# A change to a kernel

A Trainium2 kernel in Tile. Each change is traced through the code before it is run; then its result is given, and at the end why.

## The inputs

From the reference program:

~~~python
D_MODEL = 1024
BATCH = 1
SEQ = 512
DEPTH = 1
FOX_HEADS = 8
FOX_HEAD_DIM = 64
FOX_WIDTH = FOX_HEADS * FOX_HEAD_DIM
Q_BLOCK = 128
SSD_HEADS = 8
SSD_HEAD_DIM = 64
SSD_WIDTH = SSD_HEADS * SSD_HEAD_DIM
SSD_GROUPS = 2
SSD_STATE = 64
SSD_CONV = 4
SSD_CHUNK = 128
SSD_CONV_DIM = SSD_WIDTH + 2 * SSD_GROUPS * SSD_STATE
S5_GROUP = 16
S5_WIDTH = 512
S5_GROUPS = S5_WIDTH // S5_GROUP
S5_STATE = 64
D_FF = 2816
FFN_CONV = 3
N_BRANCH = 3
BRANCH_WIDTH = 512
ALPHA = (2 * DEPTH) ** 0.25
BETA = (8 * DEPTH) ** -0.25
LN_EPS = 1e-5
RMS_EPS = 1e-5
D_IN_PROJ = 3 * FOX_WIDTH + FOX_HEADS + SSD_WIDTH + SSD_CONV_DIM + SSD_HEADS + S5_WIDTH + N_BRANCH * D_MODEL
kernel_name = "fox_ssd_s5_gated_hybrid_deepnorm"
_first_inputs = setup_inputs
_narrow_inputs = setup_inputs
~~~

The reference program's inputs, by name, type and shape:

~~~text
x: float32 [1, 512, 1024]
w_in: float32 [1, 1024, 6416]
fox_f_bias: float32 [1, 8]
ssd_conv_w: float32 [1, 4, 768]
ssd_conv_b: float32 [1, 768]
ssd_dt_bias: float32 [1, 8]
ssd_a_log: float32 [1, 8]
ssd_d: float32 [1, 8]
ssd_norm_w: float32 [1, 512]
s5_a_re: float32 [1, 32, 64]
s5_a_im: float32 [1, 32, 64]
s5_b_re: float32 [1, 32, 64, 16]
s5_b_im: float32 [1, 32, 64, 16]
s5_c_re: float32 [1, 32, 16, 64]
s5_c_im: float32 [1, 32, 16, 64]
s5_log_step: float32 [1, 32]
s5_d: float32 [1, 512]
s5_w_glu: float32 [1, 512, 512]
s5_b_glu: float32 [1, 512]
w_branch: float32 [1, 3, 512, 1024]
b_gate: float32 [1, 3, 1024]
w_out: float32 [1, 1024, 1024]
ln1_g: float32 [1, 1024]
ln1_b: float32 [1, 1024]
ffn_w_up: float32 [1, 1024, 5632]
ffn_conv_w: float32 [1, 3, 5632]
ffn_conv_b: float32 [1, 5632]
ffn_w_down: float32 [1, 2816, 1024]
ln2_g: float32 [1, 1024]
ln2_b: float32 [1, 1024]
~~~

## The kernel

This version passes the check below. Parts that the changes do not touch are left out, as marked.

~~~python
from contextlib import ExitStack
import numpy as np
import concourse.bass as bass
import concourse.tile as tile
from concourse import mybir
from concourse._compat import with_exitstack
F32 = mybir.dt.float32
F32R = mybir.dt.float32r
I32 = mybir.dt.int32
AF = mybir.ActivationFunctionType
ALU = mybir.AluOpType
AX = mybir.AxisListType
P = 128
L = 512
D = 1024
KT = D // P
NB = L // P
H = 8
DFF = 2816
NF = DFF // P
ALPHA = 2.0 ** 0.25
EPS = 1e-5
BIG = 1e30
GELU_C = 0.7978845608028654
LOG1P = [2.0 / 1, 2.0 / 3, 2.0 / 5, 2.0 / 7, 2.0 / 9, 2.0 / 11, 2.0 / 13, 2.0 / 15]
TWO_PI_HI = 6.28125
TWO_PI_MID = 0.0019340515136718750
TWO_PI_LO = 1.2556659146e-06
INV_TWO_PI = 0.15915494309189535
MAGIC = 12582912.0
PI_SAFE = 3.1415925
EXP_LO, EXP_HI = -87.0, 88.0
LOG2E = 1.4426950408889634
LN2_HI, LN2_LO = 0.693359375, -2.12194440e-4
EXP_C = [1.0, 1.0, 1 / 2, 1 / 6, 1 / 24, 1 / 120, 1 / 720, 1 / 5040]
COLS = {}
_c = 0
for _n, _w in [("b_gate", 24), ("ssd_w", 24), ("ssd_b", 6), ("norm_w", 4), ("b_glu", 4),
               ("ln1_g", 8), ("ln1_b", 8), ("ffn_w", 132), ("ffn_b", 44),
               ("a_re", 32), ("a_im", 32), ("log_step", 32), ("sgn", 2), ("a_log", 8), ("ssd_d", 8)]:
    COLS[_n] = (_c, _c + _w)
    _c += _w
NCOLS = _c
NSLOT = 60
AHEAD = 3
ORDER = ("xbc0 xbc1 xbc2 xbc3 xbc4 z xbc5 v qk0 qk1 qk2 qk3".split() + ["g"] * 8 + ["glu0", "glu1"] + ["g"] * 16)
DNLAG = 2
class Stream:
    def __init__(self, tc, raw, ring, ahead, plan, slots, keep):
        self.tc, self.nc, self.raw, self.ring, self.ahead = tc, tc.nc, raw, ring, ahead
        self.slots, self.keep = slots, keep
        self.plan, self.out, self.made, self.used = plan, [], 0, 0
    def prefetch(self, n):
        nc = self.nc
        while self.made < min(n, len(self.plan)):
            key, src = self.plan[self.made]
            w = self.raw.tile([P, 1024], F32, name="wraw", tag="wraw")
            if self.made:
                nc.sync.dma_start(out=w, in_=src)
            else:
                hi = self.ring.tile([P, 1024], F32R, name="whi", tag="whi")
                lo = self.ring.tile([P, 1024], F32R, name="wlo", tag="wlo")
                for hf in range(2):
                    h_ = slice(hf * 512, (hf + 1) * 512)
                    nc.sync.dma_start(out=w[:, h_], in_=src[:, h_])
                    nc.scalar.activation(hi[:, h_], w[:, h_], AF.Copy)
                    nc.vector.tensor_tensor(out=lo[:, h_], in0=w[:, h_], in1=hi[:, h_].bitcast(F32), op=ALU.subtract)
                    if not hf:
                        self.between()
                r = (hi, lo)
            if key in self.keep:
                r = []
                for hf in range(2):
                    hi, lo = (self.slots.tile([P, 512], F32R, name="wk" + c_, tag="s2") for c_ in "hl")
                    ws = w[:, hf * 512:(hf + 1) * 512]
                    nc.scalar.activation(hi, ws, AF.Copy)
                    nc.vector.tensor_tensor(out=lo, in0=ws, in1=hi.bitcast(F32), op=ALU.subtract)
                    r.append((hi, lo))
            elif self.made:
                hi = self.ring.tile([P, 1024], F32R, name="whi", tag="whi")
                lo = self.ring.tile([P, 1024], F32R, name="wlo", tag="wlo")
                nc.scalar.activation(hi, w, AF.Copy)
                nc.vector.tensor_tensor(out=lo, in0=w, in1=hi.bitcast(F32), op=ALU.subtract)
                r = (hi, lo)
            self.out.append(r)
            self.made += 1
    def get(self, *key):
        assert self.plan[self.used][0] == key, (self.plan[self.used][0], key)
        self.prefetch(self.used + 1 + self.ahead)
        self.used += 1
        return self.out[self.used - 1]
@with_exitstack
def hybrid_trunk_kernel(ctx: ExitStack, tc: tile.TileContext, a, out):
    nc = tc.nc
    pe, dve, act, pool, sp = nc.tensor, nc.vector, nc.scalar, nc.gpsimd, nc.sync
    const = ctx.enter_context(tc.tile_pool(name="const", bufs=1))
    rawp = ctx.enter_context(tc.tile_pool(name="rawp", bufs=2))
    ringp = ctx.enter_context(tc.tile_pool(name="ringp", bufs=4))
    accp = ctx.enter_context(tc.tile_pool(name="accp", bufs=4, space=bass.MemoryType.PSUM))
    psp = ctx.enter_context(tc.tile_pool(name="psp", bufs=4, space=bass.MemoryType.PSUM))
    tiny = ctx.enter_context(tc.tile_pool(name="tiny", bufs=1))
    xpool = ctx.enter_context(tc.tile_pool(name="xpool", bufs=4))
    half = ctx.enter_context(tc.tile_pool(name="half", bufs=NSLOT))
    def acc(shape=(P, 512)):
        return accp.tile(list(shape), F32, name="acc", tag="acc")
    def ps(shape=(P, 512)):
        return psp.tile(list(shape), F32, name="ps", tag="ps")
    def s2(shape, dt=F32, name="s2"):
        return half.tile(list(shape), dt, name=name, tag="s2")
    def pair(name):
        return s2([P, L], F32R, name=name + "h"), s2([P, L], F32R, name=name + "l")
    def x_tiles(name):
        t = [tuple(xpool.tile([P, 4, L], F32R, name=name + c_, tag="x8") for c_ in "hl") for _ in range(2)]
        return t, [(t[k // 4][0][:, k % 4, :], t[k // 4][1][:, k % 4, :]) for k in range(KT)]
    def small(shape, name, dt=F32):
        return const.tile(list(shape), dt, name=name, tag=name)
    def tmp(shape, name, bufs=2):
        return tiny.tile(list(shape), F32, name=name, tag=name, bufs=bufs)
    def tt(o, x, y, op, eng=None):
        (eng or dve).tensor_tensor(out=o, in0=x, in1=y, op=op)
    def ts(o, x, s1, op0, s2_=None, op1=None, eng=None):
        if op1 is None:
            (eng or dve).tensor_scalar(out=o, in0=x, scalar1=s1, scalar2=None, op0=op0)
        else:
            (eng or dve).tensor_scalar(out=o, in0=x, scalar1=s1, scalar2=s2_, op0=op0, op1=op1)
    def stt(o, x, s, y, op0, op1):
        dve.scalar_tensor_tensor(out=o, in0=x, scalar=s, in1=y, op0=op0, op1=op1)
    def split(hi, lo, x, scale=None):
        if scale is None:
            act.activation(hi, x, AF.Copy)
            tt(lo, x, hi.bitcast(F32), ALU.subtract)
        else:
            act.activation(hi, x, AF.Copy, scale=scale)
            stt(lo, x, scale, hi.bitcast(F32), ALU.mult, ALU.subtract)
    def mm3(o, w, x, first, last):
        pe.matmul(o, w[0], x[0], start=first, stop=False)
        pe.matmul(o, w[0], x[1], start=False, stop=False)
        pe.matmul(o, w[1], x[0], start=False, stop=last)
    def col(n, i, j=None):
        c0 = COLS[n][0]
        return cols[:, c0 + i:c0 + (i + 1 if j is None else j)]
    def last1(x):
        return x.rearrange("p (a o) -> p a o", o=1)
    plan = [(("u", j), a["w_u"][j]) for j in range(4)]
    gates = [(r, j) for j in range(KT) for r in range(3)]
    def tiles_of(tok, gi):
        n_, j = tok.rstrip("0123456789"), int(tok.lstrip("abcdefghijklmnopqrstuvwxyz") or 0)
        if n_ in ("z", "v"):
            return [((n_, i), a["w_" + n_][i]) for i in range(4)]
        if n_ == "g":
            r, j = gates[gi]
            return [(("gate", r, j), a["w_gate"][8 * r + j])]
        return [((c_, j), a["w_" + c_][j]) for c_ in (n_ if n_ == "qk" else [n_])]
    gi = 0
    for tok in ORDER:
        plan += tiles_of(tok, gi)
        gi += tok == "g"
    assert gi == len(gates)
    plan += [(("br", r, i), a["w_branch"][r, i]) for i in range(4) for r in range(3)]
    plan += [(("out", k), a["w_out"][k]) for k in range(KT)]
# ... lines 161 to 165 left out
    NR = 4
    keep = {("out", k) for k in range(KT)}
    plan += [(("dn", 1, i), a["w_dn"][1, i]) for i in range(NF // 2 - NR)]
    W = Stream(tc, rawp, ringp, AHEAD, plan, half, keep)
# ... lines 170 to 173 left out
    def load_x(k):
        xraw[k] = s2([P, L], name="xraw")
        sp.dma_start(out=xraw[k], in_=a["xT"][k])
# ... lines 177 to 181 left out
    with tc.high_priority():
        load_x(0)
        sp.dma_start(out=fdw, in_=a["w_fd"])
        split(xp[0][0], xp[0][1], xraw[0])
        split(fd[:, :, 0:16], fd[:, :, 16:32], fdw)
    def second_x():
        load_x(1)
        split(xp[1][0], xp[1][1], xraw[1])
    W.between = second_x
    W.prefetch(1)
    load_x(2)
    split(xp[2][0], xp[2][1], xraw[2])
    W.prefetch(2)
    load_x(3)
# ... lines 196 to 199 left out
    def gemm_T(wid, consume):
        wh, wl = W.get(*wid)
        o = acc()
        for k in range(KT):
            s = slice(k * P, (k + 1) * P)
            mm3(o, (wh[:, s], wl[:, s]), xp[k], k == 0, k == KT - 1)
            if k == 3:
                yield
        with tc.high_priority():
            consume(o)
        yield
    def gemm_N(nm, consume):
        o = [acc() for _ in range(NB)]
        for k in range(KT):
            if k % 2 == 0:
                wh, wl = W.get(nm, k // 2)
            s = slice((k % 2) * 512, (k % 2 + 1) * 512)
            for b in range(NB):
                t = slice(b * P, (b + 1) * P)
                xh, xl = xp[k][0][:, t], xp[k][1][:, t]
# ... lines 220 to 224 left out
        with tc.high_priority():
            for b in range(NB):
                consume(b, o[b])
        yield
    def fill_first():
        fps = ps([32, L])
        o = [acc() for _ in range(4)]
        for i in range(4):
            W.ahead = 1 if i < 2 else AHEAD
            wh, wl = W.get("u", i)
            for kk in range(2):
                k = 2 * i + kk
                if k + 3 < KT:
                    split(xp[k + 3][0], xp[k + 3][1], xraw[k + 3])
                if k + 4 < KT:
                    load_x(k + 4)
# ... lines 241 to 262 left out
    V = {}
# ... lines 264 to 269 left out
    def fd_task():
        fd_y = V.pop("fd_y")
        y_ps = ps([P, 4, 16])
        for b in range(NB):
            pe.matmul(y_ps[:, b, :], fd_y[:, b * P:(b + 1) * P], fdc[:, 3:19], start=True, stop=True)
        S64 = [P, 64]
        yk = tmp(S64, "fdyk", 1)
        dve.tensor_copy(yk, y_ps.rearrange("p a b -> p (a b)"))
        e_, s_, s2_, p_ = (tmp(S64, "fd" + c_, 1) for c_ in "espq")
        stt(e_, yk, -1.0, yk, ALU.mult, ALU.max)
        act.activation(e_, e_, AF.Exp, scale=-1.0)
        wd = small([P, 16], "wd")
        dve.memset(wd[:, 0:8], -1.0)
        act.activation(wd[:, 8:16], col("a_log", 0, 8), AF.Exp)
        ts(wd[:, 8:16], wd[:, 8:16], -1.0, ALU.mult)
        yield 1
        ts(s_, e_, 2.0, ALU.add)
        dve.reciprocal(s_, s_)
        tt(s_, s_, e_, ALU.mult)
        tt(s2_, s_, s_, ALU.mult)
        ts(p_, s2_, LOG1P[7], ALU.mult)
        for c_ in (6, 5, 4, 3, 2, 1):
            stt(p_, p_, LOG1P[c_], s2_, ALU.add, ALU.mult)
        stt(p_, p_, LOG1P[0], s_, ALU.add, ALU.mult)
        stt(spl.rearrange("p a b -> p (a b)"), yk, 0.0, p_, ALU.max, ALU.add)
        ld = small([P, 4, 16], "ld")
        tt(ld, spl, wd.rearrange("p (o a) -> p o a", o=1).to_broadcast([P, 4, 16]), ALU.mult)
        yield 1
        ld_ps = ps([16, L])
        for b in range(NB):
            pe.transpose(ld_ps[:, b * P:(b + 1) * P], ld[:, b, :], ident)
        ones = small([16, P], "ones")
        dve.memset(ones, 1.0)
        cum = s2([16, L], name="cum")
        init = None
        for b in range(NB):
            s = slice(b * P, (b + 1) * P)
            if b:
                init = tmp([16, 1], "cini", 4)
                tt(init, cum[:, b * P - 1:b * P], fdc[0:16, 2:3], ALU.mult)
            dve.tensor_tensor_scan(out=cum[:, s], data0=ones, data1=ld_ps[:, s],
                                   initial=init if b else 0.0, op0=ALU.mult, op1=ALU.add)
        yield 1
        sp.dma_start(out=drc, in_=cum)
        ct_ps = ps([P, 4, 16])
        for b in range(NB):
            pe.transpose(ct_ps[:, b, :], cum[:, b * P:(b + 1) * P], ident[0:16, 0:16])
        dve.tensor_copy(cumt, ct_ps)
        ts(hbg, col("b_glu", 0, 4), 0.5, ALU.mult)
        ts(hb_gate, col("b_gate", 0, 24), 0.5, ALU.mult)
        V["cum"] = True
        yield 1
    G32 = [P, 32]
    SC = {}
    drg = tc.dram_tile([240, 4 * P], F32, name="drg")
    sg_neg, sg_pos = col("sgn", 0), col("sgn", 1)
    def exp_acc(o, x):
        k, r, p, keep = (tmp(G32, "ex" + c_, 1) for c_ in "krpm")
        ki = tiny.tile(G32, I32, name="exi", tag="exi", bufs=1)
# ... lines 329 to 342 left out
    def cmul(orr, oi, ar, ai, br, bi, shape, eng):
        t_ = s2([P, 4] + list(shape[1:]))
        t1, t2, t3, t4 = (t_[:, i] for i in range(4))
        tt(t1, ar, br, ALU.mult, eng)
        tt(t2, ai, bi, ALU.mult, eng)
        tt(t3, ar, bi, ALU.mult, eng)
        tt(t4, ai, br, ALU.mult, eng)
        tt(orr, t1, t2, ALU.subtract, eng)
        tt(oi, t3, t4, ALU.add, eng)
    raw = {}
    def s5_load():
        for n in ("b1", "b2", "c1", "c2"):
            raw[n] = s2([P, 32, 16], name="s5" + n)
            sp.dma_start(out=raw[n], in_=a["s5_" + n])
        SC["dsk"] = dsk = s2([P, 4, P], name="s5dsk")
        sp.dma_start(out=dsk[96:128], in_=a["s5_dskip"])
        zer = s2([112, 4 * P], name="zer")
        pool.memset(zer, 0.0)
        sp.dma_start(out=drg[128:240, :], in_=zer)
        yield 1
    def s5_const():
# ... lines 364 to 366 left out
        are, aim = col("a_re", 0, 32), col("a_im", 0, 32)
# ... lines 368 to 402 left out
        def bc(x, n):
            return x.to_broadcast([P, 32, n])
        bb1, bb2 = s2([P, 32, 16], name="s5bb1"), s2([P, 32, 16], name="s5bb2")
        krb, kib = bc(last1(q_["kr"]), 16), bc(last1(q_["ki"]), 16)
        b1, b2, c1, c2 = (raw[n] for n in ("b1", "b2", "c1", "c2"))
        ts(b2, b2, sg_neg, ALU.mult, eng=pool)
        ts(c1, c1, sg_pos, ALU.mult, eng=pool)
        ts(c2, c2, -1.0, ALU.mult, eng=pool)
        t1, t2 = s2([P, 32, 16]), s2([P, 32, 16])
        tt(t1, b1, krb, ALU.mult)
        tt(t2, b1, kib, ALU.mult)
        tt(bb1, b2, kib, ALU.mult)
        tt(bb2, b2, krb, ALU.mult)
        tt(bb1, bb1, t1, ALU.add)
        tt(bb2, bb2, t2, ALU.subtract)
        Tr, Ti = s2([P, 32, 9], name="s5Tr"), s2([P, 32, 9], name="s5Ti")
        dve.memset(Tr[:, :, 8:9], 1.0)
        dve.memset(Ti[:, :, 8:9], 0.0)
        dve.tensor_copy(Tr[:, :, 7], q_["ar"])
        dve.tensor_copy(Ti[:, :, 7], q_["ai"])
        yield 1
        cmul(Tr[:, :, 6], Ti[:, :, 6], Tr[:, :, 7], Ti[:, :, 7], Tr[:, :, 7], Ti[:, :, 7], G32, dve)
        for hi_, n in ((6, 2), (4, 4)):
            cmul(Tr[:, :, hi_ - n:hi_], Ti[:, :, hi_ - n:hi_],
                 Tr[:, :, hi_:hi_ + n], Ti[:, :, hi_:hi_ + n],
                 bc(Tr[:, :, hi_:hi_ + 1], n), bc(Ti[:, :, hi_:hi_ + 1], n), [P, 32, n], dve)
        SC.update(Tr=Tr, Ti=Ti, bb1=bb1, bb2=bb2, c1=c1, c2=c2, rho=q_["rho"])
        yield 1
        ur, ui = q_["cs"], q_["sn"]
        def square():
            nonlocal ur, ui
            vr, vi = tmp(G32, "s5ur", 3), tmp(G32, "s5ui", 3)
            cmul(vr, vi, ur, ui, ur, ui, G32, pool)
            ur, ui = vr, vi
        ph = []
        for _ in range(3):
            square()
        for m in range(2):
            f_ = s2([P, 2, 32, 8], name="s5f")
            fr, fi = f_[:, 0], f_[:, 1]
            pool.memset(fr[:, :, 0:1], 1.0)
            pool.memset(fi[:, :, 0:1], 0.0)
            pool.tensor_copy(fr[:, :, 1], ur)
            pool.tensor_copy(fi[:, :, 1], ui)
            for n in (2, 4):
                square()
                cmul(fr[:, :, n:2 * n], fi[:, :, n:2 * n], fr[:, :, 0:n], fi[:, :, 0:n],
                     bc(last1(ur), n), bc(last1(ui), n), [P, 32, n], pool)
            ts(fi, fi, sg_pos, ALU.mult, eng=pool)
            ph.append((fr, fi))
            if m == 0:
                square()
        SC["ph"] = ph
        yield 1
    s5m, s5u, s5y = {}, {}, {}
    def s5_prep(qt):
        Tr, Ti, c1, c2, dsk = (SC[n] for n in ("Tr", "Ti", "c1", "c2", "dsk"))
        gr = slice(8 * qt, 8 * qt + 8)
        SH = [P, 4, 8, 16]
        def halves(name):
            return [s2(SH, name=name) for _ in range(2)]
        def outer(o, j0, x, y, eng):
            for v_ in range(2):
                g4 = slice(8 * qt + 4 * v_, 8 * qt + 4 * v_ + 4)
                def pw(t_):
                    return t_[:, g4, j0:j0 + 8].rearrange("p a (b o) -> p a b o", o=1).to_broadcast(SH)
                def ch(m):
                    return m[:, g4].rearrange("p a (o b) -> p a o b", o=1).to_broadcast(SH)
                u1 = s2(SH)
                tt(u1, pw(Ti), ch(y), ALU.mult, eng)
                tt(o[v_], pw(Tr), ch(x), ALU.mult, eng)
                tt(o[v_], o[v_], u1, ALU.add, eng)
        im_ = halves("s5I")
        outer(im_, 1, SC["bb1"], SC["bb2"], dve)
        iv = [im_[g // 4][:, g % 4].rearrange("p s h -> p (s h)") for g in range(8)]
        yield 3
        g_ps = ps([P, 8, 16])
        for g in range(8):
            pe.matmul(g_ps[:, g, :], iv[g], c1[:, 8 * qt + g, :], start=True, stop=True)
        gsb = s2([P, 8, 16], name="s5g")
        act.copy(gsb, g_ps)
        it = []
        for v_ in range(2):
            tp = ps([P, 4, P])
            for j in range(4):
                pe.transpose(tp[:, j, :], iv[4 * v_ + j], ident)
            i_ = s2([P, 4, P], name="s5IT")
            act.copy(i_, tp)
            it += [i_[:, j] for j in range(4)]
        tt(gsb[96:128], gsb[96:128], dsk[96:128, qt].rearrange("p (a c) -> p a c", a=8), ALU.add)
        sp.dma_start(out=drg[0:128, P * qt:P * qt + P], in_=gsb.rearrange("p a c -> p (a c)"))
        (fr, fi), (hr, hi_) = SC["ph"]
        E8 = [P, 8, 8, 8]
        er, ei = s2([P, 8, 64], name="s5Er"), s2([P, 8, 64], name="s5Ei")
        ta, tb = s2(E8), s2(E8)
        def lo8(m):
            return m[:, gr].rearrange("p g (o b) -> p g o b", o=1).to_broadcast(E8)
        def hi8(m):
            return m[:, gr].rearrange("p g (a o) -> p g a o", o=1).to_broadcast(E8)
        er4, ei4 = (m.rearrange("p g (a b) -> p g a b", b=8) for m in (er, ei))
        tt(ta, hi8(hr), lo8(fr), ALU.mult, pool)
        tt(er4, hi8(hi_), lo8(fi), ALU.mult, pool)
        tt(er4, ta, er4, ALU.subtract, pool)
        tt(tb, hi8(hr), lo8(fi), ALU.mult, pool)
        tt(ei4, hi8(hi_), lo8(fr), ALU.mult, pool)
        tt(ei4, tb, ei4, ALU.add, pool)
        rho = s2([P, 8, 64], name="s5rho")
        dve.tensor_copy(rho, last1(SC["rho"][:, gr]).to_broadcast([P, 8, 64]))
        dve.memset(rho[:, :, 0:1], 0.0)
        yield 2
        mts = []
        for v_ in range(2):
            mt = s2([P, 8, 64], name="s5Mt")
            sp.dma_start(out=mt, in_=bass.AP(drg.tensor, drg.offset + P * qt + 64 * v_,
                                             [[4 * P, P], [16 * 4 * P, 8], [1, 64]]))
            mts.append(mt)
        om = halves("s5O")
        outer(om, 0, c1, c2, pool)
        yield 2
        mm_ = []
        for v_ in range(2):
            m_ = s2(SH, name="s5M")
            dve.tensor_copy(m_.rearrange("p g t h -> p t g h"), mts[v_].rearrange("p t (g h) -> p t g h", h=16))
            mm_ += [m_[:, g].rearrange("p t h -> p (t h)") for g in range(4)]
        ov = [om[g // 4][:, g % 4].rearrange("p t h -> p (t h)") for g in range(8)]
        s5m[qt] = (mm_, it, ov, er, ei, rho)
        yield 2
    def u_consume(qt, o):
        up = s2([P, 8, 64], name="up")
        act.copy(up.rearrange("p s c -> p c s"), o.rearrange("p (c s) -> p c s", s=8))
        dru = tc.dram_tile([P, 512], F32, name="dru%d" % qt)
        sp.dma_start(out=dru, in_=up.rearrange("p s c -> p (s c)"))
        s5u[qt] = dru
    def u_load(qt):
        uu = s2([P, 8, 64], name="s5U")
        src = s5u[qt].rearrange("(g h) (s c) -> s h g c", h=16, c=64)
        for s_ in range(8):
            sp.dma_start(out=uu[16 * s_:16 * s_ + 16], in_=src[s_])
        s5u[qt] = uu
    LOH, HIH = slice(0, 64), slice(64, 128)
    def s5_run(qt):
        u_load(qt)
        yield 2
        mm_, it, om, er, ei, rho = s5m.pop(qt)
        uu = s5u.pop(qt)
        v = ps([P, 8, 64])
        for g in range(8):
            pe.matmul(v[:, g, :], it[g], uu[:, g, :], start=True, stop=True)
        vs = s2([P, 8, 64], name="s5V")
        act.copy(vs[LOH], v[HIH])
        act.copy(vs[HIH], v[LOH])
        w = s2([P, 8, 64], name="s5W")
        tt(w, v, er, ALU.mult)
        tt(vs, vs, ei, ALU.mult)
        tt(w, w, vs, ALU.add)
        sc = s2([P, 512], name="s5S")
        dve.tensor_tensor_scan(out=sc, data0=rho.rearrange("p a c -> p (a c)"), data1=w.rearrange("p a c -> p (a c)"),
                               initial=0.0, op0=ALU.mult, op1=ALU.add)
        yield 2
        sw = s2([P, 512], name="s5Sw")
        act.copy(sw[LOH], sc[HIH])
        act.copy(sw[HIH], sc[LOH])
        xx = s2([P, 8, 64], name="s5X")
        dve.memset(xx[:, :, 0:1], 0.0)
        sv, swv = (m.rearrange("p (a c) -> p a c", c=64) for m in (sc, sw))
        x1_, c63 = xx[:, :, 1:64], slice(0, 63)
        tt(x1_, sv[:, :, c63], er[:, :, c63], ALU.mult)
        tt(swv[:, :, c63], swv[:, :, c63], ei[:, :, c63], ALU.mult)
        tt(x1_, x1_, swv[:, :, c63], ALU.subtract)
        yield 4
        y = ps([P, 8, 64])
        for g in range(8):
            pe.matmul(y[:, g, :], mm_[g], uu[:, g, :], start=True, stop=False)
            pe.matmul(y[:, g, :], om[g], xx[:, g, :], start=False, stop=True)
        ysb = s2([P, 8, 64], name="s5Y")
        act.copy(ysb, y)
        yield 4
        dry = tc.dram_tile([P, 512], F32, name="dry%d" % qt)
        dst = dry.rearrange("(g h) (t c) -> t h g c", h=16, c=64)
        for t in range(8):
            sp.dma_start(out=dst[7 - t], in_=ysb[16 * t:16 * t + 16])
        yield 3
        yt = s2([P, 512], name="s5yt")
        sp.dma_start(out=yt, in_=dry)
        yield 3
        g1, g2 = s2([P, 512]), s2([P, 512], name="s5g2")
        tt(g1, yt, yt, ALU.mult, pool)
        ts(g1, g1, 0.044715, ALU.mult, 1.0, ALU.add, eng=pool)
        tt(g1, g1, yt, ALU.mult, pool)
        yield 3
        act.activation(g1, g1, AF.Tanh, scale=GELU_C)
        gy = pair("gy")
        stt(g2, g1, 1.0, yt, ALU.add, ALU.mult)
        split(gy[0], gy[1], g2)
        s5y[qt] = (g2, gy)
        yield 1
    ycT = []
    def glu_unit(i):
        wh, wl = W.get("glu", i)
        for jj in range(2):
            j = 2 * i + jj
            o = acc()
            for k in range(4):
                s = slice((4 * jj + k) * P, (4 * jj + k + 1) * P)
                mm3(o, (wh[:, s], wl[:, s]), s5y[k][1], k == 0, k == 3)
# ... lines 608 to 612 left out
            ycT.append(pair("yc"))
            hv, lv = (x_.rearrange("p (c s) -> p c s", s=8) for x_ in ycT[j])
            split(hv, lv, rv, 0.25)
            yield
    xbc, zt = {}, {}
    def xbc_consume(j):
        def f(o):
            c_ = s2([P, L], name="cv")
            act.activation(c_, o, AF.Identity, scale=hw[:, 4 * j + 3:4 * j + 4], bias=hw[:, 24 + j:25 + j])
            for d_ in (1, 2, 3):
                stt(c_[:, d_:], o[:, :L - d_], hw[:, 4 * j + 3 - d_:4 * j + 4 - d_], c_[:, d_:], ALU.mult, ALU.add)
            th = s2([P, L], name="cvt")
            act.activation(th, c_, AF.Tanh)
            r = s2([P, L], name="xbc")
            stt(r, th, 1.0, c_, ALU.add, ALU.mult)
            xbc[j] = r
        return f
    def z_consume(b, o):
        th = s2([P, L], name="zth")
        act.activation(th, o, AF.Tanh, scale=0.5)
        z_ = s2([P, L], name="z")
        stt(z_, th, 1.0, o, ALU.add, ALU.mult)
        zt[b] = z_
    yb_tok = {}
    st = {}
    S8 = [P, 8, 64]
    def b8(x, n=64):
        return last1(x).to_broadcast([P, 8, n])
    def ssd_chunk(c):
        t = slice(c * P, (c + 1) * P)
        arow = [s2([P, 4, P], name="arow") for _ in range(2)]
        for g in range(2):
            sp.dma_start(out=arow[g], in_=drc[8 + 4 * g:12 + 4 * g, t].rearrange("h (o l) -> o h l", o=1)
                         .broadcast_to([P, 4, P]))
        acs = cumt[:, c, 8:16]
        cbp = [ps([P, P]) for _ in range(2)]
        for g in range(2):
            r = slice(64 * g, 64 * g + 64)
            pe.matmul(cbp[g], xbc[4][r, t], xbc[5][r, t], start=True, stop=True)
        cbm = s2([P, 2, P], name="cbm")
        for g in range(2):
            tt(cbm[:, g, :], cbp[g], tri, ALU.mult)
        xps = ps([P, 4, P])
        for j in range(4):
            pe.transpose(xps[:, j, :], xbc[j][:, t], ident)
        xv = xps.rearrange("p a (b d) -> p (a b) d", d=64)
        xdt = s2(S8, name="xdt")
        tt(xdt, xv, b8(spl[:, c, 8:16]), ALU.mult)
        xd = s2(S8, name="xd")
        tt(xd, xv, b8(col("ssd_d", 0, 8)), ALU.mult)
        if c < NB - 1:
            bps = ps([P, P])
            pe.transpose(bps, xbc[4][:, t], ident)
            bsb = s2([P, P], name="bsb")
            act.copy(bsb, bps)
        yield 3
        df = []
        for g in range(2):
            d_ = s2([P, 4, P], name="df")
            for h in range(4):
                ts(d_[:, h, :], arow[g][:, h, :], acs[:, 4 * g + h:4 * g + h + 1], ALU.subtract, 0.0, ALU.min)
            act.activation(d_, d_, AF.Exp)
            df.append(d_)
        ea = tmp([P, 8], "ea")
        act.activation(ea, acs, AF.Exp)
        if c < NB - 1:
            de = tmp([P, 8], "de")
            for g in range(2):
                tt(de[:, 4 * g:4 * g + 4], arow[g][:, :, P - 1], acs[:, 4 * g:4 * g + 4], ALU.subtract)
            act.activation(de, de, AF.Exp)
            cd = tmp([P, 4], "cd")
            for g in range(2):
                r = slice(64 * g, 64 * g + 64)
                act.activation(cd[r], arow[g][r, :, P - 1], AF.Exp)
        yield 2
        for g in range(2):
            tt(df[g], df[g], cbm[:, g, :].rearrange("p (o l) -> p o l", o=1).to_broadcast([P, 4, P]), ALU.mult)
        if c < NB - 1:
            xde = s2(S8, name="xde")
            tt(xde, xdt, b8(de), ALU.mult, pool)
        yield 1
        yp = ps([P, 8, 64])
        for h in range(8):
            pe.matmul(yp[:, h, :], df[h // 4][:, h % 4, :], xdt[:, h, :], start=True, stop=True)
        ysum = s2(S8, name="ysum")
        tt(ysum, yp, xd, ALU.add)
        if c:
            yo = [ps([P, 4, 64]) for _ in range(2)]
            for g in range(2):
                r = slice(64 * g, 64 * g + 64)
                pe.matmul(yo[g].rearrange("p a b -> p (a b)"), xbc[5][r, t],
                          st["s"][r].rearrange("p a b -> p (a b)"), start=True, stop=True)
            yof = s2(S8, name="yof")
            for g in range(2):
                h4 = slice(4 * g, 4 * g + 4)
                tt(yof[:, h4], yo[g], last1(ea[:, h4]).to_broadcast([P, 4, 64]), ALU.mult)
            tt(ysum, ysum, yof, ALU.add)
        if c < NB - 1:
            sps = ps([P, 4, 64])
            for g in range(2):
                r = slice(64 * g, 64 * g + 64)
                pe.matmul(sps[r].rearrange("p a b -> p (a b)"), bsb[:, r],
                          xde[:, 4 * g:4 * g + 4, :].rearrange("p a b -> p (a b)"), start=True, stop=True)
            ns = s2([P, 4, 64], name="st")
            if c == 0:
                dve.tensor_copy(ns, sps)
            else:
                so = s2([P, 4, 64], name="so")
                tt(so, st["s"], last1(cd).to_broadcast([P, 4, 64]), ALU.mult, pool)
                tt(ns, so, sps, ALU.add)
            st["s"] = ns
        yz = s2(S8, name="yz")
        stt(yz.rearrange("p a b -> p (a b)"), ysum.rearrange("p a b -> p (a b)"), 0.5, zt[c], ALU.mult, ALU.mult)
        ss = tmp([P, 2], "ss")
        junk = s2([P, 256], name="junk")
        for g in range(2):
            act.activation(junk, yz[:, 4 * g:4 * g + 4, :].rearrange("p a b -> p (a b)"), AF.Square,
                           accum_out=ss[:, g:g + 1])
        yield 6
        ts(ss, ss, 1.0 / 256, ALU.mult, EPS, ALU.add, eng=pool)
        rs = tmp([P, 2], "rs")
        tt(rs, ss, mhalf[:, 0:2], ALU.pow, pool)
        yn = s2(S8, name="yn")
        for g in range(2):
            ts(yn[:, 4 * g:4 * g + 4, :], yz[:, 4 * g:4 * g + 4, :], rs[:, g:g + 1], ALU.mult)
        yb_tok[c] = yn
        yield 1
    ybT = []
    def yb_task():
        for j in range(4):
            tp = ps([P, L])
            for b in range(NB):
                pe.transpose(tp[:, b * P:(b + 1) * P], yb_tok[b].rearrange("p a b -> p (a b)")[:, j * P:(j + 1) * P],
                             ident)
            r = s2([P, L], name="yT")
            act.activation(r, tp, AF.Copy, scale=col("norm_w", j))
            ybT.append(pair("yb"))
            split(ybT[j][0], ybT[j][1], r)
            if j % 2:
                yield 2
    qT, kT, vt = {}, {}, {}
    HD = (slice(0, 64), slice(64, 128))
    def q_consume(j):
        def f(o):
            for e, r in enumerate(HD):
                q_ = s2([P, L], F32R, name="qT")
                act.mul(q_[r], o[r], -0.125)
                stt(q_[HD[1 - e]], o[r], -0.125, q_[r].bitcast(F32), ALU.mult, ALU.subtract)
                qT[2 * j + e] = q_
        return f
    def k_consume(j):
        def f(o):
            kl = s2([P, L], F32R, name="kl")
            for e, r in enumerate(HD):
                k_ = s2([P, L], F32R, name="kT")
                act.copy(k_[r], o[r])
                act.copy(k_[HD[1 - e]], o[r])
                tt(kl[r], o[r], k_[r].bitcast(F32), ALU.subtract)
                kT[2 * j + e] = (k_, kl)
        return f
    def v_consume(b, o):
        vt[b] = s2([P, L], name="v")
        act.copy(vt[b], o)
    yaT = []
    fx = {}
    fox_units = [(h, i) for h in range(H) for i in range(NB)]
    def fox_rel(u):
        h, i = fox_units[u]
        n = (i + 1) * P
        rel = s2([P, n], name="rel")
        sp.dma_start(out=rel, in_=drc[h:h + 1, 0:n].broadcast_to([P, n]))
        ts(rel, rel, cumt[:, i, h:h + 1], ALU.subtract, eng=pool)
        pool.affine_select(out=rel[:, i * P:n], in_=rel[:, i * P:n], pattern=[[-1, P]], compare_op=ALU.is_ge,
                           fill=BIG, base=0, channel_multiplier=1)
        fx["rel", u] = rel
    def fox_score(u):
        h, i = fox_units[u]
        n = (i + 1) * P
        r = HD[h % 2]
        sps = ps([P, n])
        pe.matmul(sps, qT[h][:, i * P:n], kT[h][0][:, 0:n], start=True, stop=False)
        pe.matmul(sps, qT[h][r, i * P:n], kT[h][1][r, 0:n], start=False, stop=True)
        if i == 0:
            fx["sm", h] = tmp([P, 4], "sm", 3)
        sc = s2([P, n], name="sc")
        mn = tmp([P, 1], "mn", 4)
        dve.tensor_tensor_reduce(out=sc, in0=sps, in1=fx.pop(("rel", u)), scale=1.0, scalar=3e38,
                                 op0=ALU.add, op1=ALU.min, accum_out=mn)
        act.activation(sc, sc, AF.Exp, scale=-1.0, bias=mn, accum_out=fx["sm", h][:, i:i + 1])
        fx["sc", u] = sc
    def fox_tr(u):
        h, i = fox_units[u]
        n = (i + 1) * P
        sc = fx.pop(("sc", u))
        tp = ps([P, n])
        for b in range(i + 1):
            pe.transpose(tp[:, b * P:(b + 1) * P], sc[:, b * P:(b + 1) * P], ident)
        pt = s2([P, n], name="pt")
        act.copy(pt, tp)
        fx["pt", u] = pt
    def fox_pv(u):
# ... lines 814 to 818 left out
        for b in range(i + 1):
            pe.matmul(yp[:, i, :], pt[:, b * P:(b + 1) * P], vt[b][:, 64 * h:64 * h + 64],
                      start=(b == 0), stop=(b == i))
        if i == NB - 1:
            rc = tmp([P, 4], "rc")
            dve.reciprocal(rc, fx.pop(("sm", h)))
# ... lines 825 to 827 left out
    def fox_out(j):
        ya = fx.pop(("ya", j))
        tp = ps([P, L])
        for b in range(NB):
            pe.transpose(tp[:, b * P:(b + 1) * P], ya[:, b].rearrange("p a b -> p (a b)"), ident)
        yaT.append(pair("ya"))
        r = s2([P, L], name="yaf")
        act.copy(r, tp)
        split(yaT[j][0], yaT[j][1], r)
    def fox_task():
        nu = len(fox_units)
        pend = []
        for u in range(-6, nu + 6):
            if 0 <= u - 4 < nu:
                fox_pv(u - 4)
                h, i = fox_units[u - 4]
                if i == NB - 1 and h % 2:
                    pend.append((u + 1, h // 2))
            if 0 <= u - 2 < nu:
                fox_tr(u - 2)
            if 0 <= u < nu:
                fox_score(u)
            if 0 <= u + 6 < nu:
                fox_rel(u + 6)
            if pend and u > pend[0][0]:
                fox_out(pend.pop(0)[1])
            if u >= 0:
                yield 1.25
        while pend:
            yield 1
            fox_out(pend.pop(0)[1])
    gt, mT = {}, []
    def gate_consume(r, j):
        def f(o):
            g = s2([P, L], name="gate")
            act.activation(g, o, AF.Tanh, scale=0.5, bias=hb_gate[:, 8 * r + j:8 * r + j + 1])
            gt[r, j] = g
        return f
    def merge(i):
# ... lines 867 to 881 left out
        for jj in range(2):
            mT.append(pair("mT"))
            split(mT[2 * i + jj][0], mT[2 * i + jj][1], m[jj], 0.5)
    def fillers():
        yield from fill_first()
        gi = 0
        for tok in ORDER:
            n_, j = tok.rstrip("0123456789"), int(tok.lstrip("abcdefghijklmnopqrstuvwxyz") or 0)
            if n_ == "xbc":
                yield from gemm_T(("xbc", j), xbc_consume(j))
            elif n_ == "qk":
                yield from gemm_T(("q", j), q_consume(j))
                yield from gemm_T(("k", j), k_consume(j))
            elif n_ == "g":
                r, jj = gates[gi]
                gi += 1
                yield from gemm_T(("gate", r, jj), gate_consume(r, jj))
            elif n_ == "glu":
                yield from glu_unit(j)
            else:
                yield from gemm_N(n_, z_consume if n_ == "z" else v_consume)
    def output_and_ffn():
        HS = [slice(0, 512), slice(512, 1024)]
        def bcast_row(nm):
            r = [s2([P, 512], name=nm) for _ in range(2)]
            for hf in range(2):
                sp.dma_start(out=r[hf], in_=a[nm][:, hf * 512:(hf + 1) * 512].broadcast_to([P, 512]))
            return r
        ln1g, ln1b = bcast_row("ln1_g"), bcast_row("ln1_b")
        x1g, x1T = x_tiles("x1T")
        drx = [tc.dram_tile([P, D], F32, name="drx%d" % b) for b in range(NB)]
        def bn(bs, hf, r):
            dve.bn_stats(out=bs[:, hf, :], in_=r)
        def norm_scalars(bs):
            mv = tmp([P, 2], "mv", 4)
            dve.bn_aggr(out=mv, in_=bs)
            rs = tmp([P, 1], "lrs", 4)
            ts(rs, mv[:, 1:2], EPS, ALU.add, eng=pool)
            tt(rs, rs, mhalf[:, 0:1], ALU.pow, pool)
            return mv[:, 0:1], rs
        def norm1(b, o):
# ... lines 923 to 936 left out
            for hf in range(2):
# ... lines 938 to 941 left out
                for kk in range(4):
# ... lines 943 to 946 left out
                    else:
                        ts(f[:, kk, :], tp[:, kk, :], col("ln1_g", k), ALU.mult, col("ln1_b", k), ALU.add)
                split(x1g[hf][0][:, :, t], x1g[hf][1][:, :, t], f)
            yield 1
            for hf in range(2):
# ... lines 952 to 970 left out
        def advance(g):
            if g is not None:
                if g[1] <= 1:
                    g[1] = next(g[0], 99)
                else:
                    g[1] -= 1
        wo, prev = [], None
        for b in range(NB):
            gen = out_block(b, wo)
            cur = None
            while True:
                try:
                    next(gen)
# ... lines 984 to 986 left out
                advance(prev)
            while prev is not None and prev[1] < 99:
                advance(prev)
            prev = [norm1(b, cur), 0]
            advance(prev)
        hT = {}
        def conv3(o, ch):
            w0 = 3 * ch
            r = s2([P, L], name="cv3")
            act.activation(r, o, AF.Identity, scale=col("ffn_w", w0 + 2), bias=col("ffn_b", ch))
            for d_ in (1, 2):
                stt(r[:, d_:], o[:, :L - d_], col("ffn_w", w0 + 2 - d_), r[:, d_:], ALU.mult, ALU.add)
            return r
        def ffn_consume(j, ov, og):
            v_ = conv3(ov, j)
            g_ = conv3(og, NF + j)
            act.activation(g_, g_, AF.Silu)
            tt(v_, v_, g_, ALU.mult)
            hT[j] = pair("hT")
            split(hT[j][0], hT[j][1], v_)
        def up(o, wt, t, task=None):
            for k in range(KT):
                s = slice(k * P, (k + 1) * P)
                mm3(o[:, t], (wt[0][:, s], wt[1][:, s]), (x1T[k][0][:, t], x1T[k][1][:, t]), k == 0, k == KT - 1)
                if k % 2:
                    advance(task)
        def down1(o, hh, hl, wh, wl, k):
            pe.matmul(o, hh, wh, start=(k == 0), stop=False)
            pe.matmul(o, hh, wl, start=False, stop=False)
            pe.matmul(o, hl, wh, start=False, stop=(k == NF - 1))
        def down(banks, wt, i):
            for kk in range(2):
                k = 2 * i + kk
                for b in range(NB):
                    t = slice(b * P, (b + 1) * P)
                    for cs, o in banks[b]:
                        wh, wl = (w_[:, kk * 512 + cs.start:kk * 512 + cs.stop] for w_ in wt)
                        down1(o, hT[k][0][:, t], hT[k][1][:, t], wh, wl, k)
        first = [("val", 0), ("ffg", 0), ("val", 1), ("ffg", 1)]
        wt, o2 = [], []
        for n_ in first:
            wt.append(W.get(*n_))
            o2.append(acc())
            up(o2[-1], wt[-1], slice(0, 256), prev)
        while prev[1] < 99:
            advance(prev)
        for i in range(4):
            up(o2[i], wt[i], slice(256, L))
            if i % 2:
                ffn_consume(i // 2, o2[i - 1], o2[i])
        dn0 = None
        for j in range(2, NF):
            ov = acc()
            up(ov, W.get("val", j), slice(0, L))
            og = acc()
            up(og, W.get("ffg", j), slice(0, L))
            ffn_consume(j, ov, og)
            if j % 2 and j >= 2 * DNLAG + 1:
                if dn0 is None:
                    dn0 = [[(slice(0, 512), ps())] for _ in range(NB)]
                i = j // 2 - DNLAG
                down(dn0, W.get("dn", 0, i), i)
        _, res = x_tiles("res")
        for i in range(NF // 2 - NR, NF // 2):
            w = rawp.tile([P, 1024], F32, name="wraw", tag="wraw")
            sp.dma_start(out=w, in_=a["w_dn"][1, i])
            for kk in range(2):
                r_ = res[2 * (i - NF // 2 + NR) + kk]
                split(r_[0], r_[1], w[:, HS[kk]])
        ln2g, ln2b = bcast_row("ln2_g"), bcast_row("ln2_b")
        for i in range(NF // 2 - DNLAG, NF // 2):
            down(dn0, W.get("dn", 0, i), i)
        QS = [slice(0, 256), slice(256, 512)]
        rr = []
        for b in range(NB):
            r = [s2([P, 512], name="r") for _ in range(2)]
            for hf in range(2):
                sp.dma_start(out=r[hf], in_=drx[b][:, HS[hf]])
            stt(r[0], r[0], ALPHA, dn0[b][0][1], ALU.mult, ALU.add)
            bs = tmp([P, 4, 6], "bs4", 4)
            for q_ in range(2):
                bn(bs, q_, r[0][:, QS[q_]])
            rr.append((r, bs))
        dn1 = [[(slice(0, 512), acc())] for _ in range(NB - 1)]
        dn1.append([(QS[0], acc((P, 256))), (QS[1], ps((P, 256)))])
        for i in range(NF // 2 - NR):
            down(dn1, W.get("dn", 1, i), i)
        for b in range(NB):
            t = slice(b * P, (b + 1) * P)
            r, bs = rr[b]
            for cs, o in dn1[b]:
                for k in range(NF - 2 * NR, NF):
                    wh, wl = (w_[:, cs] for w_ in res[k - NF + 2 * NR])
                    down1(o, hT[k][0][:, t], hT[k][1][:, t], wh, wl, k)
                stt(r[1][:, cs], r[1][:, cs], ALPHA, o, ALU.mult, ALU.add)
                for q_ in range(2):
                    if cs.start <= QS[q_].start < cs.stop:
                        bn(bs, 2 + q_, r[1][:, QS[q_]])
            mean, rs = norm_scalars(bs)
            for hf in range(2):
                stt(r[hf], r[hf], mean, ln2g[hf], ALU.subtract, ALU.mult)
            for hf in range(2):
                for q_ in (QS if b == NB - 1 else [HS[0]]):
                    stt(r[hf][:, q_], r[hf][:, q_], rs, ln2b[hf][:, q_], ALU.mult, ALU.add)
                    sp.dma_start(out=out[b * P:(b + 1) * P, hf * 512 + q_.start:hf * 512 + q_.stop], in_=r[hf][:, q_])
    def memsets():
        pool.memset(mhalf, -0.5)
        yield 1
    tasks = [(0, memsets()), (9, fd_task()), (2, s5_load()), (5, s5_const())]
    tasks += [(14 + 6 * qt, s5_prep(qt)) for qt in range(4)]
    tasks += [(19 + 7 * qt, s5_run(qt)) for qt in range(4)]
    tasks += [(29 + 8 * c, ssd_chunk(c)) for c in range(NB)]
    tasks += [(65, yb_task()), (46, fox_task())]
    def drive(fill, tasks):
        live = [[u, g] for u, g in tasks]
        unit = 0
        for _ in fill:
            for e in list(live):
                if e[0] <= unit:
                    n = next(e[1], None)
                    if n is None:
                        live.remove(e)
                    else:
                        e[0] = unit + n
            unit += 1
        while live:
            for e in list(live):
                if e[0] <= unit:
                    n = next(e[1], None)
                    if n is None:
                        live.remove(e)
                    else:
                        e[0] = unit + n
            unit += 1
    drive(fillers(), tasks)
    for i in range(4):
        merge(i)
    output_and_ffn()
def _tiles_t(w, c0, n):
    k = w.shape[0] // P
    return w[:, c0:c0 + n * P].reshape(k, P, n, P).transpose(2, 1, 0, 3).reshape(n, P, k * P)
def _tiles_n(w, c0):
    n = w.shape[0] // 256
    return w[:, c0:c0 + 512].reshape(n, 2, P, 512).transpose(0, 2, 1, 3).reshape(n, P, 1024)
def _pairs(w):
    n = w.shape[1] // 256
    return w.reshape(4, P, n, 2, P).transpose(2, 1, 3, 0, 4).reshape(n, P, 1024)
def _cols(v):
    return v.reshape(-1, P).T
def layout(i):
    g = {k: np.asarray(v) for k, v in i.items()}
    x, w = g["x"][0], g["w_in"][0]
    c = np.ascontiguousarray
    d = {}
    d["x"] = c(x)
    d["xT"] = c(x.T).reshape(KT, P, L)
    fd = np.concatenate([w[:, 1536:1544], w[:, 2824:2832]], axis=1)
    d["w_fd"] = c(fd.reshape(KT, P, 16).transpose(1, 0, 2))
    d["w_u"] = c(_tiles_n(w, 2832))
    d["w_xbc"] = c(_tiles_t(w, 2056, 6))
    d["w_z"] = c(_tiles_n(w, 1544))
    d["w_q"] = c(_tiles_t(w, 0, 4))
    d["w_k"] = c(_tiles_t(w, 512, 4))
    d["w_v"] = c(_tiles_n(w, 1024))
    d["w_gate"] = c(_tiles_t(w, 3344, 24))
    d["w_glu"] = c(_pairs(g["s5_w_glu"][0]))
    d["w_branch"] = c(np.stack([_pairs(g["w_branch"][0, r]) for r in range(3)]))
    d["w_out"] = c(g["w_out"][0].reshape(KT, P, D))
    d["w_up"] = c(_tiles_t(g["ffn_w_up"][0], 0, 2 * NF))
    dn = g["ffn_w_down"][0]
    d["w_dn"] = c(np.stack([_tiles_n(dn, 0), _tiles_n(dn, 512)]))
    d["ln1_g"], d["ln1_b"] = c(g["ln1_g"]), c(g["ln1_b"])
    d["ln2_g"], d["ln2_b"] = c(g["ln2_g"]), c(g["ln2_b"])
    sgn = np.repeat(np.array([-1, 1], np.float32), 8)
    keep = np.repeat(np.array([1, 0], np.float32), 8)
    fdc = np.zeros((32, 19), np.float32)
# ... lines 1163 to 1167 left out
    def dup(m):
        return np.concatenate([m.T, m.T], axis=0)
    def stack(re, im):
        return c(np.concatenate([re.transpose(1, 0, 2), im.transpose(1, 0, 2)], axis=0))
# ... lines 1172 to 1185 left out
    cols = np.zeros((P, NCOLS), np.float32)
    for n, (c0, c1) in COLS.items():
        cols[:, c0:c1] = parts[n]
    d["cols"] = cols
    br, bi = g["s5_b_re"][0], g["s5_b_im"][0]
# ... lines 1191 to 1201 left out
def kernel(**inputs):
    import concourse.bacc as bacc
    from concourse.bass_utils import run_bass_kernel_spmd
    nc = bacc.Bacc("TRN2", target_bir_lowering=False, num_devices=1)
    arrays = layout(inputs)
    aps = {k: nc.dram_tensor(k, v.shape, mybir.dt.from_np(v.dtype), kind="ExternalInput").ap()
           for k, v in arrays.items()}
    out = nc.dram_tensor("out", (L, D), F32, kind="ExternalOutput").ap()
    with tile.TileContext(nc) as tc:
        hybrid_trunk_kernel(tc, aps, out)
    r = run_bass_kernel_spmd(nc, [arrays], core_ids=[0])
    return r.results[0]["out"].reshape(1, L, D)
~~~

## The check

Each version is built for the chip and then run in the instruction-level simulator with its race detector on. The run must end, and the outputs must be finite and agree with the reference within bounds. A version can fail by a data race, a semaphore race, a deadlock, NaN or inf, wrong values, a read of memory that it has not written, or a refusal by the build. The simulator fills memory that was never written with NaN and refuses most reads of bytes that still belong to an earlier tile. Tile gives a tile its slot at its first write; tiles of one tag take their slots in the order in which the code first writes them, while other ready work may be reordered; a deadlock over slots is found when the kernel is built.

## Change 1, to the kernel above

~~~diff
--- before.py
+++ after.py
@@ -43,7 +43,7 @@
 NCOLS = _c
 NSLOT = 60
 AHEAD = 3
-ORDER = ("xbc0 xbc1 xbc2 xbc3 xbc4 z xbc5 v qk0 qk1 qk2 qk3".split() + ["g"] * 8 + ["glu0", "glu1"] + ["g"] * 16)
+ORDER = ("xbc0 xbc1 xbc2 xbc3 xbc4 z xbc5 v qk0 qk1 qk2 qk3".split() + ["g"] * 18 + ["glu0", "glu1"] + ["g"] * 6)
 DNLAG = 2
 class Stream:
     def __init__(self, tc, raw, ring, ahead, plan, slots, keep):
@@ -471,11 +471,13 @@
                 u1 = s2(SH)
                 tt(u1, pw(Ti), ch(y), ALU.mult, eng)
                 tt(o[v_], pw(Tr), ch(x), ALU.mult, eng)
+                yield 1
                 tt(o[v_], o[v_], u1, ALU.add, eng)
+                yield 1
         im_ = halves("s5I")
-        outer(im_, 1, SC["bb1"], SC["bb2"], dve)
+        yield from outer(im_, 1, SC["bb1"], SC["bb2"], dve)
         iv = [im_[g // 4][:, g % 4].rearrange("p s h -> p (s h)") for g in range(8)]
-        yield 3
+        yield 1
         g_ps = ps([P, 8, 16])
         for g in range(8):
             pe.matmul(g_ps[:, g, :], iv[g], c1[:, 8 * qt + g, :], start=True, stop=True)
@@ -517,16 +519,16 @@
                                              [[4 * P, P], [16 * 4 * P, 8], [1, 64]]))
             mts.append(mt)
         om = halves("s5O")
-        outer(om, 0, c1, c2, pool)
-        yield 2
+        yield from outer(om, 0, c1, c2, pool)
         mm_ = []
         for v_ in range(2):
             m_ = s2(SH, name="s5M")
             dve.tensor_copy(m_.rearrange("p g t h -> p t g h"), mts[v_].rearrange("p t (g h) -> p t g h", h=16))
             mm_ += [m_[:, g].rearrange("p t h -> p (t h)") for g in range(4)]
+            yield 1
         ov = [om[g // 4][:, g % 4].rearrange("p t h -> p (t h)") for g in range(8)]
         s5m[qt] = (mm_, it, ov, er, ei, rho)
-        yield 2
+        yield 1
     def u_consume(qt, o):
         up = s2([P, 8, 64], name="up")
         act.copy(up.rearrange("p s c -> p c s"), o.rearrange("p (c s) -> p c s", s=8))
@@ -673,6 +675,7 @@
                 ts(d_[:, h, :], arow[g][:, h, :], acs[:, 4 * g + h:4 * g + h + 1], ALU.subtract, 0.0, ALU.min)
             act.activation(d_, d_, AF.Exp)
             df.append(d_)
+            yield 1
         ea = tmp([P, 8], "ea")
         act.activation(ea, acs, AF.Exp)
         if c < NB - 1:
@@ -1093,10 +1096,10 @@
         pool.memset(mhalf, -0.5)
         yield 1
     tasks = [(0, memsets()), (9, fd_task()), (2, s5_load()), (5, s5_const())]
-    tasks += [(14 + 6 * qt, s5_prep(qt)) for qt in range(4)]
-    tasks += [(19 + 7 * qt, s5_run(qt)) for qt in range(4)]
-    tasks += [(29 + 8 * c, ssd_chunk(c)) for c in range(NB)]
-    tasks += [(65, yb_task()), (46, fox_task())]
+    tasks += [(14 + 9 * qt, s5_prep(qt)) for qt in range(4)]
+    tasks += [(26 + 10 * qt, s5_run(qt)) for qt in range(4)]
+    tasks += [(33 + 10 * c, ssd_chunk(c)) for c in range(NB)]
+    tasks += [(80, yb_task()), (48, fox_task())]
     def drive(fill, tasks):
         live = [[u, g] for u, g in tasks]
         unit = 0
~~~

### Trace

1. The hunks in order.
 - `ORDER`: 18 gates come before glu0/glu1 instead of 8. The stream plan is built from `ORDER` and shifts with it. Each gate holds one "s2" slot.
 - `outer` becomes a generator with two yields per half; both callers use `yield from`. It touches the "s2" tiles u1 and o[v_].
 - The `s5_prep` delays change, and a yield sits between the two m_ copies.
 - `ssd_chunk` gains a yield after each g in the df loop.
 - Start units: prep 14+9qt, run 26+10qt, chunks 33+10c, yb 80, fox 48.
 No shape, operand, engine or PSUM bank changes.

2. Does the plan still match the consumer? `tiles_of` and `fillers` both walk `ORDER`, and both index `gates[gi]`. 18+6 = 24, so `assert gi == len(gates)` holds and `W.get` meets its keys.

3. Is `outer` fully run? A bare call to a generator would do nothing, but both calls are `yield from`. u1 is local and `pw`/`ch` are used before the yield. Closed.

4. Is s5m ready at its pop? prep(0) runs at 14, 15, 16, 17, 18, 19, 21, 22, 23, 24, 25, 26, 27, and `s5m[qt] =` falls at 27+9qt. run(qt) pops two units after its start, at 28+10qt. That gives 27/28, 36/38, 45/48, 54/58. Ready each time.

5. SSD order. A chunk now runs at +0, +3, +4, +5, +7, +8, +14. `st["s"]` is written at 41+10c and next read at 51+10c. `yb_tok[3]` is set at 63+14 = 77, and yb starts at 80. The 2-buffer tags ea, de, cd and ss are used within one chunk's span. Closed.

6. Is `s5y[3]` there for glu0? Run steps total 2+2+4+4+3+3+3 = 21, so s5y lands at 47, 57, 67, 77. The old code set s5y[3] at 61 and passed, so its glu0 was at 62 or later. Ten gates of two units each move that to 82 or later. Enough.

7. Do the 60 "s2" slots still suffice? Tiles take slots in code order, so at each first write the earlier tiles whose last reader comes later in the code must number under 60, unless such a reader can be reordered ahead of the blocked write. Unit counts for fill_first and gemm_N are partly left out. gemm_N has 96 matmuls against 24 for gemm_T's two units, so 8 units is a natural estimate, and the same for fill_first. The passing schedule bounds their sum F+2Z: glu0 needs 44+F+2Z ≥ 62, and kT[0] must exist at unit 46, so it lies in 18..31. The estimate is 24.

8. Test the estimate on the passing code at unit 53, when chunk 3 starts:
 - q/k/v 24 (q 8, k 8, kl 4, v 4);
 - fox about 10 (rel 6, sc 2, pt 2);
 - one gate, xbc 6, zt 1;
 - ssd: yn 2, yz 1, st 1, arow 2, cbm, xdt, xd = 9;
 - run(2): g1 and yt, 2;
 - s5y[0], s5y[1]: 6.
 Sum 59. That agrees with NSLOT = 60 being tuned tight.

 The fox pace matters. `e[0] = unit + 1.25` is compared with whole units, so a fox step comes every 2 units, at 48+2u now.

9. The new code at unit 53, when chunk 2 starts:
 - q/k/v 24, since head 0 frees its pair only after score u=3 at 54;
 - fox at u=2: rel 6, sc 2, pt 1 = 9;
 - gate 1, xbc 6, and zt[2], zt[3] 2;
 - ssd: yn0, yz1, st 3, plus arow 2, cbm, xdt, xd, bsb 6 = 9;
 - prep(3), at 53 of 41..54: it 2, er, ei, rho, om 2, m_ 2 = 9;
 - run(2), started 46, y matmuls at 54: uu, xx, mm_ 2, om 2 = 6;
 - run(1): yt 1;
 - s5y[0]: 3.
 Sum 70. The S5 work is stretched into the time when q, k and v are all live, whereas the old prep(3) was done at 39. If the hidden yields put the fill 7 units later, q/k/v is 16 and no gate exists, leaving about 61.

10. Does the count recover later? Just before glu0, near unit 87:
 - gates 18;
 - s5y 12, as (g2, gy) for four qt. glu_unit's lines are partly left out, so g2's reader there is not seen; without it the figure is 8;
 - ybT 8, yaT 2 (fox_out(0) at u=13, unit 74);
 - q/k/v: heads 0 to 4 are released at 54, 62, 70, 78, 86, leaving 24-2-3-2-3-2 = 12;
 - fox 11 (rel 6, sc 2, pt 2, ya 1).
 Sum 63. At 82, while `yb_task` still reads the four yn tiles: 14+11+15+12+4+6+2 = 64. At unit 63 the same sum is 19+11+6+6+1+9+6+1+6 = 65. Several places exceed 60, not one.

11. Can reordering free a slot in time? Gates are read only in `merge`, s5y only in glu, and ybT in merge. All of those sit behind the blocked first write, because their inputs or their `acc` tiles wait for work that takes later "s2" slots. A rel tile is released by the reduce that writes sc, also a later slot. A few PE reads of qT/kT could run ahead, bounded by the 4 "ps" buffers, but each score's PSUM tile drains only through an sc slot. This relief covers a slot or two, not ten. The waits are then circular: a tile waits for a slot whose holder's last reader waits behind it.

12. Other places. Per-unit PSUM use is ordered by Tile, and splitting `outer` touches none. drg and drc accesses keep their writer-before-reader code order: column block qt of drg is written at 19+9qt and read at 21+9qt. No new operand is illegal, and SBUF total is unchanged.

13. Weighing. Values, keys and readiness all hold. The one fault is slot pressure: about 70 live tiles at unit 53, then 65, 64 and 63 later, against `NSLOT = 60`, on a count that puts the passing code at 59. The uncertainty is the left-out yields. The forecast is a slot deadlock found when the kernel is built.

Verdict before the run: it deadlocks (chance of passing: 14 in 100).

### Result

The version deadlocked.

~~~text
DeadlockException: Deadlock detected!
Tile ea_2831 (needed by I-2832, InstActivation from kernel.py::680) is waiting for a slot of tag 'ea' (without tag= or offset=, a tile's tag is its name) of pool 'tiny' (bufs=2); all of that tag's slots are held by ea_1954, ea_2422.
Tile ps_2115 (needed by I-2117, InstMatmult from kernel.py::706) is waiting for a slot of tag 'ps' (without tag= or offset=, a tile's tag is its name) of pool 'psp' (bufs=4); all of that tag's slots are held by ps_1999, ps_2066, ps_2103, ps_2114.
Tile rel_1987 (needed by I-1988, InstDMACopy from kernel.py::786) is waiting for a slot of tag 's2' of pool 'half' (bufs=60); all of that tag's slots are held by bsb_1720, gyh_1882, gyl_1883, kT_1552, kT_1556, kT_1685, kT_1689, kT_1873, kT_1877, kl_1551, kl_1684, kl_1872, qT_1432, qT_1435, qT_1613, qT_1616, qT_1780, qT_1783, rel_1963, rel_1969, rel_1975, rel_1981, s5Ei_1466, s5Ei_1833, s5Er_1465, s5Er_1832, s5IT_1821, s5IT_1828, s5M_1693, s5M_1741, s5Mt_1918, s5Mt_1920, s5O_1564, s5O_1565, s5O_1922, s5S_1952, s5Ti_472, s5Tr_471, s5U_1845, s5c1_215, s5c2_217, s5g2_1745, s5rho_1842, st_1643, v_1 [cut]
Tile acc_2294 (needed by I-2295, InstMatmult from kernel.py::136) is waiting for a slot of tag 'acc' (without tag= or offset=, a tile's tag is its name) of pool 'accp' (bufs=4); all of that tag's slots are held by acc_1905, acc_2038, acc_2141, acc_2219.
Tile whi_2378 (needed by I-2380, InstActivation from kernel.py::82) is waiting for a slot of tag 'whi' (without tag= or offset=, a tile's tag is its name) of pool 'ringp' (bufs=4); all of that tag's slots are held by whi_2034, whi_2137, whi_2215, whi_2290.
Tile wraw_2566 (needed by I-2567, InstDMACopy from kernel.py::59) is waiting for a slot of tag 'wraw' (without tag= or offset=, a tile's tag is its name) of pool 'rawp' (bufs=2); all of that tag's slots are held by wraw_2376, wraw_2467.
If the tiles on a line above must be live at the same time, raise bufs= for their tag or give some of them another tag.
[cut]
~~~

## Why change 1 failed

Another version passed the same check. Against the failing version:

~~~diff
--- before.py
+++ after.py
@@ -43,7 +43,7 @@
 NCOLS = _c
 NSLOT = 60
 AHEAD = 3
-ORDER = ("xbc0 xbc1 xbc2 xbc3 xbc4 z xbc5 v qk0 qk1 qk2 qk3".split() + ["g"] * 18 + ["glu0", "glu1"] + ["g"] * 6)
+ORDER = ("xbc0 xbc1 xbc2 xbc3 xbc4 z xbc5 v qk0 qk1 qk2 qk3".split() + ["g"] * 12 + ["glu0", "glu1"] + ["g"] * 12)
 DNLAG = 2
 class Stream:
     def __init__(self, tc, raw, ring, ahead, plan, slots, keep):
@@ -543,6 +543,8 @@
         s5u[qt] = uu
     LOH, HIH = slice(0, 64), slice(64, 128)
     def s5_run(qt):
+        while qt not in s5m:
+            yield 1
         u_load(qt)
         yield 2
         mm_, it, om, er, ei, rho = s5m.pop(qt)
@@ -742,6 +744,8 @@
         yield 1
     ybT = []
     def yb_task():
+        while len(yb_tok) < NB:
+            yield 1
         for j in range(4):
             tp = ps([P, L])
             for b in range(NB):
@@ -1096,10 +1100,10 @@
         pool.memset(mhalf, -0.5)
         yield 1
     tasks = [(0, memsets()), (9, fd_task()), (2, s5_load()), (5, s5_const())]
-    tasks += [(14 + 9 * qt, s5_prep(qt)) for qt in range(4)]
-    tasks += [(26 + 10 * qt, s5_run(qt)) for qt in range(4)]
-    tasks += [(33 + 10 * c, ssd_chunk(c)) for c in range(NB)]
-    tasks += [(80, yb_task()), (48, fox_task())]
+    tasks += [(13 + 7 * qt, s5_prep(qt)) for qt in range(4)]
+    tasks += [(23 + 7 * qt, s5_run(qt)) for qt in range(4)]
+    tasks += [(30 + 8 * c, ssd_chunk(c)) for c in range(NB)]
+    tasks += [(60, yb_task()), (48, fox_task())]
     def drive(fill, tasks):
         live = [[u, g] for u, g in tasks]
         unit = 0
~~~

The message's first blocked "s2" tile is `rel_1987`: the pool of 60 is full, and `rel_1963`, `rel_1969`, `rel_1975` and `rel_1981` are already held. It is the fifth tile of the burst that `fox_task` writes before its first yield: rel for u = 0 to 5, then a score tile, then rel for u = 6. Fox starts at unit 48.

There the change has stacked other work. `s5_prep(3)`, started at 14+27 = 41, reaches its `mts` step at 48. Its split `outer` has written only one printed s5O tile (`s5O_1922`). `s5Tr`, `s5Ti`, `s5c1`, `s5c2` and both `s5Mt` therefore wait for readers later in the code. Run 2 (`s5S_1952`) and chunk 1 (`ea_1954`) are also at 48.

A rel slot is freed by the reduce that writes `sc`, a later "s2" tile. The s5Mt slots are freed by copies into later m_ tiles. The waits form a circle. The ea, ps, acc, whi and wraw lines are likely queues behind it.

The rule, from the check's terms: first writes within a tag keep code order.

The repair's task starts remove the pile. `s5_prep(3)` starts at 34 and ends at 47, before fox. `ORDER` with 12 gates lowers the later pile. Both lower real slot demand and neither silences the check, but one run does not show how much each was needed.

On a chip. The build stops while the instructions are being ordered, so no program exists and nothing reaches a chip.

The trace in hindsight. The forecast was right, and its cause was right too: step 9 decided it. The trace never tried unit 48, where the stall came, five units before its unit 53.

Step 8 is false: "q/k/v 24" at unit 53 of the passing code. Fox started at 46 there, so score u=3 ran at 52 and freed one qT and one kT. That gives 22, and the sum is 57, not "59".

The hidden yields were a guess. With `kT_1873` held and qk3 absent at 48, the result fits the estimate of 24. Step 11's "a slot or two" was also a guess: no df or cbm is in the sorted names, so reordering likely freed more. The later totals of 65, 64 and 63 were not run.

To carry over. When yields are added inside a helper or tasks are restaggered over one shared tag, count live tiles at each task's start, above all where a task writes a burst before its first yield, and include inputs whose last reader the new yields push later.
